# A change to a kernel

A Trainium2 kernel in raw Bass. Each change is traced through the code before it is run; then its result is given, and at the end why.

## The inputs

From the reference program:

~~~python
D_MODEL = 2048
BATCH = 1
SEQ = 512
DEPTH = 1
HEAD_DIM = 128
N_FOX_HEADS = 8
N_NSA_HEADS = 8
N_NSA_KV_HEADS = 2
NSA_GROUP = N_NSA_HEADS // N_NSA_KV_HEADS
FOX_WIDTH = N_FOX_HEADS * HEAD_DIM
NSA_WIDTH = N_NSA_HEADS * HEAD_DIM
NSA_KV_WIDTH = N_NSA_KV_HEADS * HEAD_DIM
MIX_WIDTH = FOX_WIDTH + NSA_WIDTH
N_BRANCH = 3
CMP_BLOCK = 32
CMP_STRIDE = 16
SEL_BLOCK = 64
N_SEL = 8
WINDOW = 512
Q_BLOCK = 128
N_BUCKETS = 32
MAX_DISTANCE = 128
D_FF = -(-(8 * D_MODEL) // (3 * 256)) * 256
N_MOD = 6
IN_SPLITS = (FOX_WIDTH, FOX_WIDTH, FOX_WIDTH, N_FOX_HEADS, NSA_WIDTH,
             N_BRANCH * NSA_KV_WIDTH, N_BRANCH * NSA_KV_WIDTH, N_BRANCH * N_NSA_HEADS)
IN_WIDTH = 3 * FOX_WIDTH + N_FOX_HEADS + NSA_WIDTH + 2 * N_BRANCH * NSA_KV_WIDTH + N_BRANCH * N_NSA_HEADS
SCALE = HEAD_DIM ** -0.5
EPS = 1e-6
NEG = -1e30
FORCE = 1e6
kernel_name = 'hymba_fox_nsa_adaln_block'
_drawn_inputs = setup_inputs
def setup_inputs(seed: int = 0) -> dict:
    key = jax.random.key(seed)
    ks = jax.random.split(key, 20)
    nrm = lambda k, shape, sc: jax.random.normal(k, shape, jnp.float32) * sc
    gain = lambda k, shape: 1.0 + 0.02 * jax.random.normal(k, shape, jnp.float32)
    return {
        'x': nrm(ks[0], (BATCH, SEQ, D_MODEL), 1.0),
        'c': nrm(ks[1], (BATCH, D_MODEL), 1.0),
        'ada_w': nrm(ks[2], (DEPTH, D_MODEL, N_MOD * D_MODEL), 0.02),
        'ada_b': nrm(ks[3], (DEPTH, N_MOD * D_MODEL), 0.02),
        'norm1_gain': gain(ks[4], (DEPTH, D_MODEL)),
        'norm2_gain': gain(ks[5], (DEPTH, D_MODEL)),
        'w_in': nrm(ks[6], (DEPTH, D_MODEL, IN_WIDTH), D_MODEL ** -0.5),
        'fox_f_bias': jax.random.uniform(ks[7], (DEPTH, N_FOX_HEADS), jnp.float32, 1.0, 4.0),
        'fox_q_gain': gain(ks[8], (DEPTH, HEAD_DIM)),
        'fox_k_gain': gain(ks[9], (DEPTH, HEAD_DIM)),
        'nsa_q_gain': gain(ks[10], (DEPTH, HEAD_DIM)),
        'nsa_k_gain': gain(ks[11], (DEPTH, N_BRANCH, HEAD_DIM)),
        'nsa_cmp_pos': nrm(ks[12], (DEPTH, 2, CMP_BLOCK, HEAD_DIM), 0.1),
        'nsa_cmp_w1': nrm(ks[13], (DEPTH, 2, CMP_BLOCK * HEAD_DIM, HEAD_DIM), (CMP_BLOCK * HEAD_DIM) ** -0.5),
        'nsa_cmp_w2': nrm(ks[14], (DEPTH, 2, HEAD_DIM, HEAD_DIM), HEAD_DIM ** -0.5),
        'rel_bias': nrm(ks[15], (N_BUCKETS, N_NSA_HEADS), 0.1),
        'mix_out_gain': gain(ks[16], (DEPTH, MIX_WIDTH)),
        'w_out': nrm(ks[17], (DEPTH, MIX_WIDTH, D_MODEL), MIX_WIDTH ** -0.5),
        'ffn_w_gate': nrm(ks[18], (DEPTH, D_MODEL, D_FF), D_MODEL ** -0.5),
        'ffn_w_up': nrm(jax.random.fold_in(ks[18], 1), (DEPTH, D_MODEL, D_FF), D_MODEL ** -0.5),
        'ffn_w_down': nrm(ks[19], (DEPTH, D_FF, D_MODEL), D_FF ** -0.5),
    }
def setup_inputs(seed=0):
    import zlib
    import numpy as np
    out = dict(_drawn_inputs(seed))
    spreads = {}
    factors = {'norm1_gain': 7.249,
     'norm2_gain': 4.745,
     'fox_q_gain': 8.0,
     'fox_k_gain': 8.0,
     'nsa_q_gain': 8.0,
     'nsa_k_gain': 8.0,
     'rel_bias': 6.188,
     'mix_out_gain': 5.473}
    for name, (base, spread) in spreads.items():
        noise = np.random.default_rng([zlib.crc32(name.encode()), seed]).standard_normal(out[name].shape)
        drawn = base * np.exp(spread * noise) if base else spread * noise
        out[name] = jnp.asarray(drawn.astype(out[name].dtype))
    for name, factor in factors.items():
        out[name] = (out[name] * factor).astype(out[name].dtype)
    return out
~~~

## The kernel

This version passes the check below. Parts that the changes do not touch are left out, as marked.

~~~python
from contextlib import ExitStack
import numpy as np
import concourse.bass as bass
from concourse import mybir
F32 = mybir.dt.float32
F32R = mybir.dt.float32r
BF16 = mybir.dt.bfloat16
ALU = mybir.AluOpType
ACT = mybir.ActivationFunctionType
AX = mybir.AxisListType
P = 128
S = 512
ST = S // P
D = 2048
KT = D // P
NH = 8
DFF = 5632
NBUCKET, MAXDIST = 32, 128
CB, CS = 32, 16
NCMP = (S - CB) // CS + 1
SCALE = P ** -0.5
EPS = 1e-6
NEG = -1e30
C_FQ, C_FV, C_FF, C_NQ, C_NK = 0, 2048, 3072, 3080, 4104
C_NV = C_NK + 768
C_NG = C_NV + 768
NSMALL = 32
CK = 2
CW = 512
NSTAGE, NW = 4, 2
GCH = KT // CK
G_OUT, G_FF = 11, 15
NFB = DFF // CW
NREV, NFWD = 640, 992
R_C, R_N1, R_N2, R_MIX, R_FQ, R_FK, R_NQ, R_NK = 0, 16, 32, 48, 64, 65, 66, 67
NPAR = 70
TS = (3, 2, 1, 0)
S_AT = {3: (0, 0), 2: (1, 0), 1: (2, 0), 0: (2, 256)}
T_AT = {0: (3, 0), 1: (4, 0), 3: (4, 384), 2: (5, 0)}
T_SB = {0: 0, 1: 512, 3: 896, 2: 1024}
P_SB = {3: 0, 2: 512, 1: 896, 0: 1152}
ACW = 256
ADA_STEPS = 128
def ada_plan():
    plan = {}
    for groups, first in ((range(2, 6), 0), (range(6, 11), ADA_STEPS // 2)):
        slots = [(g, j) for g in groups for j in range(GCH)]
        if first == 0:
            plan.update({slot: range(0) for slot in slots[:2]})
            slots = slots[2:]
        n = ADA_STEPS // 2
        for i, slot in enumerate(slots):
            plan[slot] = range(first + i * n // len(slots), first + (i + 1) * n // len(slots))
    return plan
def hybrid_layer(nc, A, out):
    with ExitStack() as ctx:
        base = (nc.sbuf_base + 63) // 64 * 64
        RH, RQ = base, base + 65536
        RW = RQ + 57344
        RX = RW + 32768
        RM = RX + 32768
        def at(name, shape, dt, offset):
            return nc.alloc_sbuf_tensor_at(name, shape, dt, offset=offset)
        def sem(name):
            return ctx.enter_context(nc.semaphore(name))
# ... lines 66 to 119 left out
        def small(name, shape, dt=F32):
            nonlocal m
            size = 2 if dt == BF16 else 4
            for n in shape[1:]:
                size *= n
            t = at(name, shape, dt, m)
            m += (size + 31) // 32 * 32
            return t
# ... lines 128 to 159 left out
        onehot = at("onehot", [NBUCKET + 1, NREV + NFWD], F32, RM + 2048)
        line = at("line", [NH, NREV + NFWD], F32, RM + 2048 + 6656)
        diag = at("diag", [P, ST, P], F32, RX + 24576)
        w2 = at("w2", [P, 2, P], F32, RX + 29184)
        hid = at("hid", [P, 2, 2 * NCMP], F32, RX + 30208)
        hid2 = at("hid2", [P, 2, 2 * NCMP], F32, RX + 30720)
        PS = ctx.enter_context(nc.psum_tensor("PS", [P, 8, S], F32))
        xT_d = nc.dram_tensor("xT_d", [P, KT * S], F32, kind="Internal").ap()
        line_d = nc.dram_tensor("line_d", [NH, NREV + NFWD], F32, kind="Internal").ap()
        consts = sem("consts")
        par_in, lines_in, small_in = sem("par_in"), sem("lines_in"), sem("small_in")
        x_in = [sem(f"x_in{t}") for t in range(ST)]
        first_in = [sem(f"ada_first_in{b}") for b in range(4)]
        par_t, par_done, act_s, dve_s = sem("par_t"), sem("par_done"), sem("act_self"), sem("dve_self")
        exp_c = sem("exp_c")
        first_acc = sem("first_acc")
        line_pe, line_sb, line_out = sem("line_pe"), sem("line_sb"), sem("line_out")
        xt_pe, xt_sb, xt_out = sem("xt_pe"), sem("xt_sb"), sem("xt_out")
        rx_done, diag_done, rb_pe, xn_done = sem("rx_done"), sem("diag_done"), sem("rb_pe"), sem("xn_done")
        mod_pe, mod_ready, part_out, small_out = sem("mod_pe"), sem("mod_ready"), sem("part_out"), sem("small_out")
        h_full, h_hi, h_lo = sem("h_full"), sem("h_hi"), sem("h_lo")
        ws_hi, ws_lo, small_pe = sem("ws_hi"), sem("ws_lo"), sem("small_pe")
        gates_e, z_done, fexp, forget_ready, gates_ready, gates_pe, gates_nat = (sem(n) for n in (
            "gates_exp", "z_done", "forget_exp", "forget_ready", "gates_ready", "gates_pe", "gates_nat"))
        stage_in = [sem(f"stage_in{b}") for b in range(NSTAGE)]
        split_in = [sem(f"split_in{b}") for b in range(NSTAGE)]
        w_hi, w_lo, w_used = sem("w_hi"), sem("w_lo"), sem("w_used")
        tile_done = sem("tile_done")
        bank_free = [sem(f"bank_free{b}") for b in range(8)]
        evac, sq_done, sq_split, ss_pe, ln_done, r_done, norm_done = (sem(n) for n in (
            "evac", "sq_done", "sq_split", "ss_pe", "ln_done", "r_done", "norm_done"))
        ada_in = [sem(f"ada_in{b}") for b in range(3)]
        ada_acc = sem("ada_acc")
        sel_ready, ready_small = sem("sel_ready"), sem("ready_small")
        s_pe, s_max, s_exp, p_done, t_pe, t_act, t_dve, o_pe, o_sb, o_ssq, ss_acc = (sem(n) for n in (
            "scores_pe", "scores_max", "scores_exp", "probs_done", "transposed_pe", "transposed_act",
            "transposed_dve", "out_pe", "out_sb", "out_squared", "squares_summed"))
        w1_in, w2_in = [sem(f"w1_in{i}") for i in range(8)], sem("w2_in")
        rel_in = [sem(f"rel_in{h}") for h in range(NH)]
        unf, hid_pe, hid_exp, hid_done, kcv_pe, kc_copied, kc_sq, kc_ss, kc_r, kc_ready, vc_ready = (
            sem(n) for n in ("unfolded", "hid_pe", "hid_exp", "hid_done", "kcv_pe",
                             "kc_copied", "kc_squared", "kc_ss", "kc_r", "kc_ready", "vc_ready"))
        sc_pe, sc_sub, sc_exp, pc_done, pct_pe, pct_sb = (sem(n) for n in (
            "cmp_scores", "cmp_shifted", "cmp_exp", "cmp_probs", "cmp_transposed", "cmp_transposed_sb"))
        pv_done, ry_ln, rh_ln, kc_ln = (sem(n) for n in ("pv_done", "ry_ln", "rh_ln", "kc_ln"))
        flip_pe, flip_sb, cmpb_in = sem("flip_pe"), sem("flip_sb"), sem("cmpb_in")
        mod2_pe, mod2_done = sem("mod2_pe"), sem("mod2_done")
        y_full, y_hi, y_lo = sem("y_full"), sem("y_hi"), sem("y_lo")
        ssy_pe, ry_done = sem("ssy_pe"), sem("ry_done")
        xT_in = [sem(f"xT_in{i}") for i in range(4)]
        x1_sq, x1_acc = sem("x1_sq"), sem("x1_acc")
        ssh_pe, rh_done, h2_t, h2_hi, h2_lo = sem("ssh_pe"), sem("rh_done"), sem("h2_t"), sem("h2_hi"), sem("h2_lo")
        g_hi, g_lo, pool_s = sem("g_hi"), sem("g_lo"), sem("pool_self")
        fin_pe, fin_sb, fin_last = sem("fin_pe"), sem("fin_sb"), sem("fin_last")
        out_sent = [sem(f"out_sent{b}") for b in range(2)]
        plan = ada_plan()
        w_in, w_o = A["w_in"][0], A["w_out"][0]
        w_in_t = w_in.rearrange("(k p) n -> p k n", p=P)
        ada_t = A["ada_w"][0].rearrange("(k p) n -> k p n", p=P)
        def group_cols(g):
            if g < 4:
                return [(C_FQ + CW * g, CW)]
            if g < 6:
                return [(C_FV + CW * (g - 4), CW)]
            if g < 8:
                return [(C_NQ + CW * (g - 6), CW)]
            if g == 8:
                return [(C_NK + 256, CW)]
            if g == 9:
                return [(C_NK, 256), (C_NV, 256)]
            return [(C_NV + 256, CW)]
        NATURAL = (4, 5, 10)
        NORMED = (0, 1, 2, 3, 6, 7, 8)
# ... lines 233 to 246 left out
        def gain_of(g, t):
            r = R_FQ if g < 2 else R_FK if g < 4 else R_NQ if g < 8 else R_NK + 1 + t // 2
            return par[:, r:r + 1]
        def bank(g, t):
            return 4 * (g % 2) + t
        def uses(g):
            return 1 + g // 2
        def normed_before(g):
            return 4 * sum(x < g for x in NORMED)
        def parts(t):
            return P_SB[t], P * (t + 1)
        UF = NH
        def await_tile(eng, g, t):
            if t < 3:
                eng.wait_ge(tile_done, 3 * g + t + 1)
            else:
                eng.wait_ge(w_used, GCH * (g + 1) if g else 2 * GCH - 1)
        def await_ff(eng, t, tiles, chunks):
            if t < 3:
                eng.wait_ge(tile_done, tiles + t + 1)
            else:
                eng.wait_ge(w_used, chunks)
# ... lines 269 to 272 left out
        def _(sp):
# ... lines 274 to 285 left out
            def free_stage(c):
                if c >= NSTAGE:
                    sp.wait_ge(w_lo, c - NSTAGE + 1)
# ... lines 289 to 307 left out
            def ada(a):
                if a >= 3:
                    sp.wait_ge(ada_acc, a - 2)
                comp, k, half = 2 + a // 32, a % 32 // 2, a % 2
                c0 = D * comp + 1024 * half
                sp.dma_start(ada_ring[:, a % 3, :], ada_t[k, :, c0:c0 + 1024]).then_inc(ada_in[a % 3], 16)
            def project_in(g):
                for j in range(GCH):
# ... lines 316 to 333 left out
                    if g == 2 and j == 1:
                        sp.dma_start(xT_d, xt0[:, :, :].rearrange("p k s -> p (k s)")).then_inc(xt_out, 16)
                        sp.wait_ge(h_lo, KT)
                        sp.wait_ge(line_out, 16)
                    if g != 6 or j >= NSTAGE:
                        for a in plan[g, j]:
                            ada(a)
# ... lines 341 to 360 left out
            for g in range(G_OUT, G_FF):
                for j in range(GCH):
# ... lines 363 to 365 left out
                    sp.dma_start(stage[:, c % NSTAGE, :, :],
                                 w_o_t[:, CK * j:CK * j + CK, c0:c0 + CW]).then_inc(stage_in[c % NSTAGE], 16)
                    if g == G_OUT and j == GCH - 1 or g == G_OUT + 1 and j < 3:
                        i = (j + 1) % GCH
                        sp.wait_ge(y_full, KT)
# ... lines 371 to 375 left out
            def columns(w, i, c):
                for j in range(GCH):
                    sp.wait_ge(w_lo, c + j - NSTAGE + 1)
                    sp.dma_start(stage[:, j % NSTAGE, :, :],
                                 w[:, CK * j:CK * j + CK, bass.ds(CW * i, CW)]).then_inc(stage_in[j % NSTAGE], 16)
            def rows_of_down(i, c):
                for j in range(GCH):
                    sp.wait_ge(w_lo, c + j - NSTAGE + 1)
                    c0 = CW * (j // 2)
                    sp.dma_start(stage[:, j % NSTAGE, :, :],
                                 down_w[:, bass.ds(4 * i + CK * (j % 2), CK), c0:c0 + CW]
                                 ).then_inc(stage_in[j % NSTAGE], 16)
# ... lines 388 to 411 left out
        def _(pe):
# ... lines 413 to 427 left out
                last.then_inc(xt_pe, 1)
            pe.wait_ge(lines_in, 32)
            n = (NREV + NFWD) // 4
            for b in range(4):
                pe.wait_ge(xt_sb, 8 + b + 1)
                mm(PS[0:NH, b, 0:n], relb[:, :], onehot[:, n * b:n * (b + 1)], start=True, stop=True).then_inc(line_pe, 1)
            pe.wait_ge(diag_done, ST)
            pe.wait_ge(xt_sb, KT)
            for t in range(ST):
                last = mm(PS[:, 7, P * t:P * (t + 1)], ones[:, :], diag[:, t, :], start=True, stop=True)
            last.then_inc(rb_pe, 1)
            def columns_tile(b, slot, kk, t, k, start, stop, rhi=None, rlo=None):
                cols = slice(P * t, P * (t + 1))
                rhi = hhi[:, k, :] if rhi is None else rhi
                rlo = hlo[:, k, :] if rlo is None else rlo
                mm(PS[:, b, :], whi[:, slot, kk, cols], rhi, start=start, stop=False)
                mm(PS[:, b, :], whi[:, slot, kk, cols], rlo, start=False, stop=False)
                return mm(PS[:, b, :], wlo[:, slot, kk, cols], rhi, start=False, stop=stop)
            def tokens_tile(b, slot, kk, t, k, start, stop):
                rows = slice(P * t, P * (t + 1))
                mm(PS[:, b, :], hhi[:, k, rows], whi[:, slot, kk, :], start=start, stop=False)
                mm(PS[:, b, :], hhi[:, k, rows], wlo[:, slot, kk, :], start=False, stop=False)
                return mm(PS[:, b, :], hlo[:, k, rows], whi[:, slot, kk, :], start=False, stop=stop)
            def first_groups():
                def shift_and_scale(j):
                    pe.wait_ge(first_acc, KT * (j + 1))
                    if j == 0:
                        pe.wait_ge(bank_free[7], 1)
                    if j >= 2:
                        pe.wait_ge(part_out, j - 1)
                    for n in range(2 * CK):
                        for half in range(2):
                            last = mm(PS[:, 7, n:n + 1], acc_first[:, half, P * n:P * (n + 1)], ones[:, 0:1],
                                      start=half == 0, stop=half == 1)
                    last.then_inc(mod_pe, 1)
                shift_and_scale(0)
                for j in range(GCH):
                    for g in range(2):
                        pe.wait_ge(w_lo, 2 * j + g + 1)
                        for t in range(4):
                            b = 4 * g + t
                            if j == 0 and b < 7:
                                pe.wait_ge(bank_free[b], 1)
                            if b == 7:
                                pe.wait_ge(mod_ready, min(j + 2, GCH))
                            alone = b == 7 and j < GCH - 1
                            if b == 7 and j == GCH - 1:
                                pe.wait_ge(part_out, GCH - 1)
                                mm(PS[:, 7, :], ident[:, :], partial[:, :], start=True, stop=False)
                            for kk in range(CK):
                                k = CK * j + kk
                                if b == 0:
                                    pe.wait_ge(h_lo, k + 1)
                                start = b != 7 and k == 0 or alone and kk == 0
                                last = columns_tile(b, g, kk, t, k, start, (kk == CK - 1) if alone else k == KT - 1)
                            if j == GCH - 1 and t < 3:
                                last.then_inc(tile_done, 1)
                        last.then_inc(w_used, 1)
                        if g == 0 and j < GCH - 1:
                            shift_and_scale(j + 1)
            def small_columns():
                pe.wait_ge(ws_lo, 1)
                pe.wait_ge(bank_free[7], uses(3))
                for k in range(KT):
                    mm(PS[0:NSMALL, 7, :], wsmall_hi[:, k, :], hhi[:, k, :], start=(k == 0), stop=False)
                    mm(PS[0:NSMALL, 7, :], wsmall_hi[:, k, :], hlo[:, k, :], start=False, stop=False)
                    last = mm(PS[0:NSMALL, 7, :], wsmall_lo[:, k, :], hhi[:, k, :], start=False, stop=(k == KT - 1))
                last.then_inc(small_pe, 1)
            def gemm(c, first_bank, free, tile, chunks=GCH, mid=None, mid_at=3, before=None, guard=None):
                for j in range(chunks):
                    pe.wait_ge(w_lo, c + j + 1)
                    for t in range(4):
                        if j == 0:
                            pe.wait_ge(bank_free[first_bank + t], free)
                            if t == 3 and guard is not None:
                                guard()
                        for kk in range(CK):
                            k = CK * j + kk
                            if before is not None and t == 0:
                                before(k)
                            last = tile(first_bank + t, j % NW, kk, t, k, k == 0, k == CK * chunks - 1)
                        if j == chunks - 1 and t < 3:
                            last.then_inc(tile_done, 1)
                    last.then_inc(w_used, 1)
                    if mid is not None and j == mid_at:
                        mid()
            def squares(g):
                for t in range(4):
                    n = normed_before(g) + t + 1
                    pe.wait_ge(sq_split, n)
                    mm(PS[:, bank(g, t), :], ones_r[:, :], sq_hi[:, t, :], start=True, stop=False)
                    mm(PS[:, bank(g, t), :], ones_r[:, :], sq_lo[:, t, :], start=False, stop=True).then_inc(ss_pe, 1)
            def project_in(g):
                mid = (lambda: squares(g - 1)) if g - 1 in NORMED and g != 6 else None
                gemm(GCH * g, bank(g, 0), uses(g), tokens_tile if g in NATURAL else columns_tile, mid=mid, mid_at=4,
                     guard=(lambda: pe.wait_ge(small_out, 1)) if g == 3 else None)
            def scores(u, q_of, k_of, bias=None):
                for i, t in enumerate(TS):
                    if u not in (0, UF):
                        pe.wait_ge(s_exp if u < UF else s_max, 4 * (u - 1) + (i + 1 if i < 2 else 4))
                    b, c0 = S_AT[t]
                    n = P * (t + 1)
                    o = PS[:, b, c0:c0 + n]
                    last = mm(o, q_of(t), k_of(n), start=True, stop=bias is None)
                    if bias is not None:
                        last = bias(o, t, n)
                    last.then_inc(s_pe, 1)
            def transposes(u):
                if u >= 1:
                    pe.wait_ge(t_act, 2 * u)
                    pe.wait_ge(t_dve, u)
                for i, t in enumerate(TS):
                    pe.wait_ge(p_done, 4 * u + i + 1)
                    for kb in range(t + 1):
                        b, c0 = T_AT[kb]
                        c0 += P * (t - kb)
                        c1 = parts(t)[0] + P * kb
                        last = tr(PS[:, b, c0:c0 + P], prob[u % 2][:, c1:c1 + P], ident[:, :])
                    last.then_inc(t_pe, 1)
            def values(u, v_of, start, stop):
                pe.wait_ge(t_act, 2 * (u + 1))
                pe.wait_ge(t_dve, u + 1)
                for kb in range(4):
                    n = S - P * kb
                    last = mm(PS[:, 6, P * kb:S], v_of(kb), probT[u % 2][:, T_SB[kb]:T_SB[kb] + n],
                              start=start and kb == 0, stop=stop and kb == 3)
                return last
            first_groups()
            squares(0)
            for g in range(2, 6):
                project_in(g)
                if g == 2:
                    small_columns()
            pe.wait_ge(sel_ready, 1)
            pe.wait_ge(forget_ready, 3)
            pe.wait_ge(gates_ready, 1)
            for b in range(8):
                pe.wait_ge(bank_free[b], uses(6 + b // 4))
            pe.wait_ge(norm_done, 16)
            for t in range(ST):
                last = tr(PS[:, 7, NSMALL * t:NSMALL * (t + 1)], fl2[:, P * t:P * (t + 1)],
                          ident[0:NSMALL, 0:NSMALL])
            last.then_inc(gates_pe, 1)
            def fox_scores(h):
                def bias(o, t, n):
                    mm(o, sel[:, h, :], cumb[:, 0:n], start=False, stop=False)
                    return mm(o[:, n - P:n], identb[:, :], maskb[:, :], start=False, stop=True)
                scores(h, lambda t: fq[:, h, P * t:P * (t + 1)], lambda n: fk[:, h, 0:n], bias)
            fox_scores(0)
            for h in range(NH + 1):
                if h + 1 < NH:
                    fox_scores(h + 1)
                if h >= 2:
                    pe.wait_ge(o_sb, h - 1)
                if h >= 1:
                    values(h - 1, lambda kb, h=h - 1: fv[:, kb, P * h:P * (h + 1)], True, True).then_inc(pv_done, 1)
# ... lines 584 to 592 left out
            def fox_mean():
                pe.wait_ge(ss_acc, NH)
                pe.wait_ge(gates_nat, 1)
                pe.wait_ge(mod2_done, 1)
                mm(PS[:, 7, :], ones[:, :], ssf[:, :], start=True, stop=True).then_inc(ssy_pe, 1)
            gemm(GCH * 6, 0, uses(6), columns_tile, mid=fox_mean)
            pe.wait_ge(o_sb, NH)
            pe.wait_ge(ry_done, 1)
            for g in range(7, 11):
# ... lines 602 to 609 left out
            def nsa_scores(h, win):
                kv = h // 4
                scores(UF + 2 * h + win, lambda t: nq[:, h, P * t:P * (t + 1)],
                       lambda n: nk[:, 2 * win + kv, 0:n])
            def cmp_scores(h):
# ... lines 615 to 627 left out
                last.then_inc(sc_pe, 1)
            pe.wait_ge(norm_done, 28)
            nsa_scores(0, 0)
            pe.wait_ge(unf, 4)
# ... lines 632 to 647 left out
            def cmp_key_squares():
                pe.wait_ge(kc_sq, 1)
                pe.wait_ge(vc_ready, 1)
                mm(PS[:, 6, 64:64 + 2 * NCMP], ones[:, :], hid2[:, 0, :], start=True, stop=True).then_inc(kc_ss, 1)
            for step in range(2 * NH + 1):
# ... lines 653 to 656 left out
                if step >= 1:
                    h, win = divmod(step - 1, 2)
                    kv = h // 4
                    if win == 0 and h >= 1:
                        pe.wait_ge(o_sb, UF + h)
                    values(UF + step - 1, lambda kb, c0=2 * P * win + P * kv: nv[:, kb, c0:c0 + P],
                           win == 0, False).then_inc(pv_done, 1)
                    if win == 1:
                        pe.wait_ge(pct_sb, h + 1)
                        mm(PS[:, 6, :], vc[:, kv, :], probcT[:, :], start=False, stop=True).then_inc(o_pe, 1)
                if step < 2 * NH:
                    h, win = divmod(step, 2)
# ... lines 669 to 676 left out
            def nsa_mean():
                pe.wait_ge(ss_acc, 2 * NH)
                mm(PS[:, 0, :], ones[:, :], ssn[:, :], start=True, stop=True).then_inc(ssy_pe, 1)
            pe.wait_ge(o_sb, 2 * NH)
            for g in range(G_OUT, G_FF):
                if g == G_OUT + 1:
# ... lines 683 to 694 left out
            def down_tile(half):
                def tile(b, slot, kk, t, k, start, stop):
                    f = CK * half + kk
                    return columns_tile(b, slot, kk, t, k, half == 0 and kk == 0, half == 1 and kk == 1,
                                        ghi[:, f, :], glo[:, f, :])
                return tile
# ... lines 701 to 728 left out
            def by_token(dg, first):
                for t in range(4):
                    pe.wait_ge(bank_free[(0, 4, 0, 0)[dg] + t], final[dg])
                for t in range(ST):
                    b = first + t
                    if dg == 0:
                        pe.wait_ge(bank_free[b], final[1])
                    if dg in (1, 2):
                        pe.wait_ge(fin_sb, 4 * (dg - 1) + t + 1)
                    for d in range(4):
                        last = tr(PS[:, b, P * d:P * (d + 1)], xT[:, 4 * dg + d, P * t:P * (t + 1)], ident[:, :])
                    last.then_inc(fin_pe, 1)
# ... lines 741 to 750 left out
        def _(act):
# ... lines 752 to 773 left out
            def hi(c):
                if c // GCH == 9:
                    act.wait_ge(split_in[c % NSTAGE], 16 * (c % GCH // NSTAGE + 1))
                act.wait_ge(stage_in[c % NSTAGE], 16 * (c // NSTAGE + 1))
                if c >= NW:
                    act.wait_ge(w_used, c - NW + 1)
                f(whi[:, c % NW, :, :], stage[:, c % NSTAGE, :, :], ACT.Copy).then_inc(w_hi, 1)
            def hi_at(c, j):
                act.wait_ge(stage_in[j % NSTAGE], (c + j - j % NSTAGE) * 4 + 16)
                act.wait_ge(w_used, c + j - NW + 1)
                f(whi[:, j % NW, :, :], stage[:, j % NSTAGE, :, :], ACT.Copy).then_inc(w_hi, 1)
            def square_tiles(g, tiles=range(4)):
                for t in tiles:
                    n = normed_before(g) + t + 1
                    act.wait_ge(evac, n)
                    if n > 4:
                        act.wait_ge(norm_done, n - 4)
                    f(sq[:, t, :], PS[:, bank(g, t), :], ACT.Square).then_inc(sq_done, 1)
                    f(sq_hi[:, t, :], PS[:, bank(g, t), :], ACT.Square).then_inc(sq_done, 1)
            def norm_factors(g):
                for t in range(4):
                    n = normed_before(g) + t + 1
                    act.wait_ge(ss_pe, n)
                    if n > 4:
                        act.wait_ge(norm_done, n - 4)
                    b = bank(g, t)
                    f(rb[:, t, :], PS[:, b, :], ACT.Ln, bias=eps[:, :], scale=1.0 / P).then_inc(bank_free[b], 1)
                    act.wait_ge(bank_free[b], uses(g + 2))
                    f(rb[:, t, :], rb[:, t, :], ACT.Exp, scale=-0.5).then_inc(r_done, 1)
            def project_in(g):
                for j in range(2 if g in (2, 6) else 0, GCH):
# ... lines 805 to 816 left out
            for j in range(GCH):
                hi(2 * j)
                act.wait_ge(mod_ready, j + 1)
                for k in (2 * j, 2 * j + 1):
                    act.wait_ge(xn_done, k + 1)
# ... lines 822 to 834 left out
            def gates():
                act.wait_ge(small_pe, 1)
                f(fl2[:, :], PS[0:NSMALL, 7, :], ACT.Exp, scale=-1.0).then_inc(gates_e, 1)
                act.wait_ge(z_done, 1)
                f(fb[:, :], fb[:, :], ACT.Exp, scale=-1.0).then_inc(fexp, 1)
                act.wait_ge(fexp, 1)
                f(fb[:, :], fb[:, :], ACT.Ln, bias=ones[0:NH, 0:1]).then_inc(fexp, 1)
            for g in range(2, 6):
                project_in(g)
            def exp_tiles(u, tiles=range(ST)):
                for i in tiles:
                    t = TS[i]
                    fox = u < UF
                    b, c0 = S_AT[t]
                    p0, n = parts(t)
                    act.wait_ge(s_max, 4 * u + (4 if fox and i == 2 else i + 1))
                    if fox and u >= 2 and i == 0:
                        act.wait_ge(t_pe, 4 * (u - 1))
                    src = PS[:, b, c0:c0 + n] if fox else prob[u % 2][:, p0:p0 + n]
                    f(prob[u % 2][:, p0:p0 + n], src, ACT.Exp, bias=nmax[:, t:t + 1], scale=1.0 if fox else -1.0,
                      accum_out=psum_row[:, t:t + 1]).then_inc(s_exp, 1)
            def transposed_out(u, blocks):
                for kb in blocks:
                    if u >= 2:
                        act.wait_ge(pv_done, u - 1)
                    act.wait_ge(t_pe, 4 * u + (2 if kb == 2 else 4))
                    b = T_AT[kb][0]
                    n = S - P * kb if kb else S
                    f(probT[u % 2][:, T_SB[kb]:T_SB[kb] + n], PS[:, b, 0:n], ACT.Copy).then_inc(t_act, 1)
            def head_out(n, dst):
                if n < UF:
                    act.wait_ge(pv_done, n + 1)
                else:
                    act.wait_ge(o_pe, n - UF + 1)
                f(dst, PS[:, 6, :], ACT.Copy)
                if n >= 1:
                    act.wait_ge(ss_acc, n)
                f(o_sq[:, :], PS[:, 6, :], ACT.Square).then_inc(o_sb, 1)
            def mean_factor(n, b, dst, width):
                act.wait_ge(ssy_pe, n)
                f(dst[:, :], PS[:, b, :], ACT.Ln, bias=eps[:, :], scale=1.0 / width).then_inc(ry_ln, 1)
                act.wait_ge(ry_ln, n)
                f(dst[:, :], dst[:, :], ACT.Exp, scale=-0.5).then_inc(ry_done, 1)
# ... lines 878 to 903 left out
            def mixed_hi(k):
                act.wait_ge(y_full, k + 1)
                f(hhi[:, k, :], (fq if k < NH else nq)[:, k % NH, :], ACT.Copy).then_inc(y_hi, 1)
# ... lines 907 to 931 left out
            def square_x1(g):
                for t in range(4):
                    n = 4 * (g - G_OUT) + t
                    act.wait_ge(bank_free[bank(g, t)], uses(g + 2))
                    if n >= 4:
                        act.wait_ge(x1_acc, n - 3)
                    f(x1_sqt[:, t, :], xT[:, n, :], ACT.Square).then_inc(x1_sq, 1)
# ... lines 939 to 956 left out
            def silu_tiles(tiles, chunks):
                for t in range(4):
                    await_ff(act, t, tiles, chunks)
                    f(silu_g[:, t, :], PS[:, 4 + t, :], ACT.Silu).then_inc(bank_free[4 + t], 1)
            def high_of_g(i):
                for t in range(4):
                    act.wait_ge(bank_free[t], uses(16) + 3 * i + 1)
                    f(ghi[:, t, :], gfull[:, t, :], ACT.Copy).then_inc(g_hi, 1)
# ... lines 965 to 988 left out
        def _(dve):
            v = nc.vector
            own = [0]
            def then(ins):
                own[0] += 1
                ins.then_inc(dve_s, 1)
                dve.wait_ge(dve_s, own[0])
# ... lines 996 to 1010 left out
            def lo(c):
                dve.wait_ge(w_hi, c + 1)
                v.tensor_tensor(wlo[:, c % NW, :, :], stage[:, c % NSTAGE, :, :], whi[:, c % NW, :, :].bitcast(F32),
                                ALU.subtract).then_inc(w_lo, 1)
            def h_low(k):
                dve.wait_ge(h_hi, k + 1)
                v.tensor_tensor(hlo[:, k, :], h1t[:, k % 4, :], hhi[:, k, :].bitcast(F32),
                                ALU.subtract).then_inc(h_lo, 1)
            def partial_out(j):
                dve.wait_ge(w_used, 2 * j + 2)
                if j == 0:
                    v.tensor_copy(partial[:, :], PS[:, 7, :]).then_inc(part_out, 1)
                else:
                    dve.wait_ge(part_out, j)
                    v.tensor_tensor(partial[:, :], PS[:, 7, :], partial[:, :], ALU.add).then_inc(part_out, 1)
            for j in range(GCH):
                for k in range(KT):
                    if k % 4 == 0:
                        dve.wait_ge(first_in[k // 4], 32 * (j + 1))
                    part = acc_first[:, k % 2, :]
                    src = ada_first[k // 4][:, k % 4, :, :].rearrange("p c n -> p (c n)")
                    if k < 2:
                        v.tensor_scalar(part, src, silu_c[:, k:k + 1], None, ALU.mult).then_inc(first_acc, 1)
                    else:
                        dve.wait_ge(first_acc, KT * j + k - 1)
                        v.scalar_tensor_tensor(out=part, in0=src, scalar=silu_c[:, k:k + 1], in1=part,
                                               op0=ALU.mult, op1=ALU.add).then_inc(first_acc, 1)
                    if k == 11 and j == 0:
                        dve.wait_ge(rb_pe, 1)
                        v.tensor_copy(ssf[:, :], PS[:, 7, :]).then_inc(bank_free[7], 1)
                    if k == 3 and j >= 1:
                        h_low(2 * j - 2)
                        h_low(2 * j - 1)
                    if k == 11 and j >= 2:
                        partial_out(j - 2)
                dve.wait_ge(mod_pe, j + 1)
                ks = slice(CK * j, CK * (j + 1))
                then(v.tensor_tensor(mod[:, 0:2, ks], PS[:, 7, 0:2 * CK].rearrange("p (c k) -> p c k", c=2),
                                     adab[:, 0:2 * KT].rearrange("p (c k) -> p c k", c=2)[:, :, ks], ALU.add))
                v.scalar_tensor_tensor(out=mod[:, 1, ks], in0=mod[:, 1, ks], scalar=1.0,
                                       in1=par[:, R_N1 + CK * j:R_N1 + CK * (j + 1)],
                                       op0=ALU.add, op1=ALU.mult).then_inc(mod_ready, 1)
            h_low(KT - 2)
            h_low(KT - 1)
            partial_out(GCH - 2)
            def lo_at(c, j):
                dve.wait_ge(w_hi, c + j + 1)
                v.tensor_tensor(wlo[:, j % NW, :, :], stage[:, j % NSTAGE, :, :], whi[:, j % NW, :, :].bitcast(F32),
                                ALU.subtract).then_inc(w_lo, 1)
            def ada(a):
                k, half = a % 32 // 2, a % 2
                part = acc[:, a // 32 % 2, 1024 * half:1024 * (half + 1)]
                dve.wait_ge(ada_in[a % 3], 16 * (a // 3 + 1))
                src = ada_ring[:, a % 3, :]
                if k == 0:
                    v.tensor_scalar(part, src, silu_c[:, 0:1], None, ALU.mult).then_inc(ada_acc, 1)
                else:
                    dve.wait_ge(ada_acc, a - 1)
                    v.scalar_tensor_tensor(out=part, in0=src, scalar=silu_c[:, k:k + 1], in1=part,
                                           op0=ALU.mult, op1=ALU.add).then_inc(ada_acc, 1)
            def tiles_out(g):
                for t in range(4):
                    await_tile(dve, g, t)
                    if g in NORMED:
                        v.tensor_scalar(tile_of(g, t), PS[:, bank(g, t), :], gain_of(g, t), None,
                                        ALU.mult).then_inc(evac, 1)
                    else:
                        v.tensor_copy(tile_of(g, t), PS[:, bank(g, t), :]).then_inc(bank_free[bank(g, t)], 1)
            def normalise(g):
                for t in range(4):
                    dve.wait_ge(r_done, normed_before(g) + t + 1)
                    v.tensor_tensor(tile_of(g, t), tile_of(g, t), rb[:, t, :], ALU.mult).then_inc(norm_done, 1)
            def mixed(k, low):
                y = (fq if k < NH else nq)[:, k % NH, :]
                if not low:
                    dve.wait_ge(ry_done, 1 if k < NH else 2)
                    v.scalar_tensor_tensor(out=y, in0=y, scalar=par[:, R_MIX + k:R_MIX + k + 1],
                                           in1=(ssf if k < NH else ssn)[:, :], op0=ALU.mult,
                                           op1=ALU.mult).then_inc(y_full, 1)
                else:
                    dve.wait_ge(y_hi, k + 1)
                    v.tensor_tensor(hlo[:, k, :], y, hhi[:, k, :].bitcast(F32), ALU.subtract).then_inc(y_lo, 1)
            def unfolded(i):
                b, kv = i // 2, i % 2
                row = nk[:, 4 + i, :]
                windows = bass.AP(tensor=row.tensor, offset=row.offset, ap=[row.ap[0], [1, CB], [CS, NCMP]])
                if i == 0:
                    dve.wait_ge(bank_free[7], uses(11))
                v.tensor_tensor(unfold[:, b, :, NCMP * kv:NCMP * (kv + 1)], windows,
                                cpos[:, CB * b:CB * (b + 1)].unsqueeze(2).to_broadcast([P, CB, NCMP]),
                                ALU.add).then_inc(unf, 1)
# ... lines 1102 to 1120 left out
            def forget_logits():
                dve.wait_ge(gates_e, 1)
                then(v.tensor_scalar(fl[0:NH, :], PS[0:NH, 7, :], fbias[:, :], None, ALU.add))
                dve.sem_inc(small_out, 1)
                then(v.tensor_scalar(fa[:, :], fl[0:NH, :], -1.0, None, ALU.mult))
                v.tensor_tensor(fb[:, :], fl[0:NH, :], fa[:, :], ALU.max).then_inc(z_done, 1)
            def forget_gates():
                dve.wait_ge(z_done, 1)
                then(v.tensor_scalar(fa[:, :], fl[0:NH, :], 0.0, None, ALU.min))
                dve.wait_ge(fexp, 2)
                then(v.tensor_tensor(fa[:, :], fb[:, :], fa[:, :], ALU.subtract))
                then(v.memset(fb[:, :], 1.0))
                then(v.tensor_tensor_scan(fl[0:NH, :], fb[:, :], fa[:, :], 0.0, ALU.mult, ALU.add))
                dve.wait_ge(sel_ready, 1)
                v.tensor_copy(cumb[0:NH, :], fl[0:NH, :]).then_inc(forget_ready, 1)
                dve.wait_ge(forget_ready, 1)
# ... lines 1137 to 1141 left out
            def branch_gates():
                then(v.tensor_scalar(fl2[:, :], fl2[:, :], 1.0, None, ALU.add))
                v.reciprocal(fl2[:, :], fl2[:, :]).then_inc(gates_ready, 1)
# ... lines 1145 to 1154 left out
            def score_tile(u, i, h):
                t = TS[i]
                b, c0 = S_AT[t]
                n = P * (t + 1)
                dve.wait_ge(s_pe, 4 * u + (i + 1 if i < 2 else 4))
                if u >= 2 and i == 0:
                    dve.wait_ge(t_pe, 4 * (u - 1))
                src = PS[:, b, c0:c0 + n]
                if u < UF:
                    v.tensor_reduce(nmax[:, t:t + 1], src, AX.X, ALU.max, negate=True).then_inc(s_max, 1)
                else:
                    p0 = P_SB[t]
                    v.tensor_tensor_reduce(out=prob[u % 2][:, p0:p0 + n], in0=src, in1=rel[:, h, P * (3 - t):S],
                                           scale=-1.0, scalar=3e38, op0=ALU.add, op1=ALU.min,
                                           accum_out=nmax[:, t:t + 1]).then_inc(s_max, 1)
            def prob_tile(u, i, gate_of):
                t = TS[i]
                p0, n = parts(t)
                dve.wait_ge(s_exp, 4 * u + i + 1)
                then(v.reciprocal(rinv[:, t:t + 1], psum_row[:, t:t + 1]))
                v.tensor_scalar(prob[u % 2][:, p0:p0 + n], prob[u % 2][:, p0:p0 + n], rinv[:, t:t + 1], gate_of(t),
                                ALU.mult, ALU.mult if gate_of(t) is not None else ALU.bypass).then_inc(p_done, 1)
            def transposed_out(u):
                if u >= 2:
                    dve.wait_ge(pv_done, u - 1)
                dve.wait_ge(t_pe, 4 * u + 3)
                v.tensor_copy(probT[u % 2][:, T_SB[1]:T_SB[1] + S], PS[:, 4, :]).then_inc(t_dve, 1)
            def unit_scores(u, h, gate_of, out=None):
                score_tile(u, 0, h)
                score_tile(u, 1, h)
                prob_tile(u, 0, gate_of)
                score_tile(u, 2, h)
                score_tile(u, 3, h)
                prob_tile(u, 1, gate_of)
                prob_tile(u, 2, gate_of)
                prob_tile(u, 3, gate_of)
                if out is not None:
                    transposed_out(out)
# ... lines 1193 to 1212 left out
            def gate_at(h, branch):
                return lambda t: gate[:, t, NH + 3 * h + branch:NH + 3 * h + branch + 1]
# ... lines 1215 to 1232 left out
            def cmp_probs(h):
                dve.wait_ge(sc_pe, h + 1)
                s = PS[:, 7, 0:ST * NSMALL].rearrange("p (t n) -> p t n", t=ST)[:, :, 0:NCMP]
                then(v.tensor_reduce(cmax[:, :], s, AX.X, ALU.max))
                if h >= 1:
                    dve.wait_ge(pct_pe, h)
                v.tensor_tensor(probc[:, :, 0:NCMP], s, cmax[:, :].unsqueeze(2).to_broadcast([P, ST, NCMP]),
                                ALU.subtract).then_inc(sc_sub, 1)
                n = 4 * h
                then(v.tensor_tensor(mod[:, 4 + n // KT, n % KT:n % KT + 4], PS[:, 7, 128 + n:132 + n],
                                     adab[:, 4 * KT + n:4 * KT + n + 4], ALU.add))
            def cmp_weights(h):
                dve.wait_ge(sc_exp, h + 1)
                then(v.tensor_reduce(csum[:, :], probc[:, :, 0:NCMP], AX.X, ALU.add))
                then(v.reciprocal(csum[:, :], csum[:, :]))
                then(v.tensor_tensor(csum[:, :], csum[:, :], gate[:, :, NH + 3 * h], ALU.mult))
                then(v.tensor_tensor(csum[:, :], csum[:, :], rowok[:, :], ALU.mult))
                v.tensor_tensor(probc[:, :, 0:NCMP], probc[:, :, 0:NCMP],
                                csum[:, :].unsqueeze(2).to_broadcast([P, ST, NCMP]), ALU.mult).then_inc(pc_done, 1)
# ... lines 1252 to 1316 left out
            def silu_times_up(i, c, tiles=range(4)):
                for t in tiles:
                    await_ff(dve, t, 3 * (G_FF + 1) + 18 * i, c + GCH)
                    v.tensor_tensor(gfull[:, t, :], PS[:, t, :], silu_g[:, t, :], ALU.mult).then_inc(bank_free[t], 1)
            def low_of_g(i, tiles=range(4)):
                for t in tiles:
                    dve.wait_ge(g_hi, 4 * i + t + 1)
                    v.tensor_tensor(glo[:, t, :], gfull[:, t, :], ghi[:, t, :].bitcast(F32),
                                    ALU.subtract).then_inc(g_lo, 1)
            def down_out(dg, tiles, chunks, first=None):
                for t in range(4):
                    n = 4 * dg + t
                    await_ff(dve, t, tiles + 3 * dg, chunks + 2 * dg + 2)
                    b = (4 * (dg % 2) if first is None else first) + t
                    v.scalar_tensor_tensor(out=xT[:, n, :], in0=PS[:, b, :], scalar=mod[:, 5, n:n + 1],
                                           in1=xT[:, n, :], op0=ALU.mult, op1=ALU.add).then_inc(bank_free[b], 1)
# ... lines 1333 to 1365 left out
        def _(pool):
            g = nc.gpsimd
            done = [0]
            def then(ins):
                done[0] += 1
                ins.then_inc(pool_s, 1)
                pool.wait_ge(pool_s, done[0])
# ... lines 1373 to 1398 left out
            def squares_low(group):
                for t in range(4):
                    n = normed_before(group) + t + 1
                    pool.wait_ge(sq_done, 2 * n)
                    g.tensor_tensor(sq_lo[:, t, :], sq[:, t, :], sq_hi[:, t, :].bitcast(F32),
                                    ALU.subtract).then_inc(sq_split, 1)
            squares_low(0)
            squares_low(1)
# ... lines 1407 to 1409 left out
            for q in range(3):
                last = g.affine_select(out=sel[:, :, :], in_=sel[:, :, :], pattern=[[-1, NH], [0, P]],
                                       compare_op=ALU.not_equal, fill=1.0, base=-32 * q, channel_multiplier=1)
                if q < 2:
                    then(last)
            last.then_inc(sel_ready, 1)
            def sum_squares(n, dst):
                pool.wait_ge(o_sb, n + 1)
                if n % NH == 0:
                    g.tensor_copy(dst[:, :], o_sq[:, :]).then_inc(ss_acc, 1)
                else:
                    pool.wait_ge(ss_acc, n)
                    g.tensor_tensor(dst[:, :], dst[:, :], o_sq[:, :], ALU.add).then_inc(ss_acc, 1)
            squares_low(2)
            squares_low(3)
# ... lines 1425 to 1434 left out
_INS = ['x', 'c', 'ada_w', 'ada_b', 'norm1_gain', 'norm2_gain', 'w_in', 'fox_f_bias', 'fox_q_gain', 'fox_k_gain',
        'nsa_q_gain', 'nsa_k_gain', 'nsa_cmp_pos', 'nsa_cmp_w1', 'nsa_cmp_w2', 'rel_bias', 'mix_out_gain', 'w_out',
        'ffn_w_gate', 'ffn_w_up', 'ffn_w_down']
def bucket_onehot():
    d = np.concatenate([S - 1 - np.arange(NREV), np.arange(NFWD) - (S - 1)])
    exact = NBUCKET // 2
    n = np.maximum(d, 1).astype(np.float64)
    large = exact + (np.log(n / exact) / np.log(MAXDIST / exact) * (NBUCKET - exact)).astype(np.int64)
    b = np.where(d < exact, d, np.minimum(large, NBUCKET - 1))
    b = np.where(d < 0, NBUCKET, b)
    return (np.arange(NBUCKET + 1)[:, None] == b[None, :]).astype(np.float32)
def kernel(**inputs):
# ... lines 1447 to 1452 left out
    for name, a in given.items():
        arrays[f"in_{name}"] = a
        aps[name] = nc.dram_tensor(f"in_{name}", a.shape, mybir.dt.from_np(a.dtype), kind="ExternalInput").ap()
    out = nc.dram_tensor("out_0", (1, S, D), F32, kind="ExternalOutput").ap()
# ... lines 1457 to 1460 left out
~~~

## The check

Each version is built for the chip and then run in the instruction-level simulator with its race detector on. The run must end, and the outputs must be finite and agree with the reference within bounds. A version can fail by a data race, a semaphore race, a deadlock, NaN or inf, wrong values, a read of memory that it has not written, or a refusal by the build. The simulator fills memory that was never written with NaN and refuses most reads of bytes that still belong to an earlier tile.

## Change 1, to the kernel above

~~~diff
--- before.py
+++ after.py
@@ -186,14 +186,14 @@
         w_hi, w_lo, w_used = sem("w_hi"), sem("w_lo"), sem("w_used")
         tile_done = sem("tile_done")
         bank_free = [sem(f"bank_free{b}") for b in range(8)]
-        evac, sq_done, sq_split, ss_pe, ln_done, r_done, norm_done = (sem(n) for n in (
-            "evac", "sq_done", "sq_split", "ss_pe", "ln_done", "r_done", "norm_done"))
+        evac, sq_done, sq_split, ss_pe, r_done, norm_done = (sem(n) for n in (
+            "evac", "sq_done", "sq_split", "ss_pe", "r_done", "norm_done"))
         ada_in = [sem(f"ada_in{b}") for b in range(3)]
         ada_acc = sem("ada_acc")
-        sel_ready, ready_small = sem("sel_ready"), sem("ready_small")
-        s_pe, s_max, s_exp, p_done, t_pe, t_act, t_dve, o_pe, o_sb, o_ssq, ss_acc = (sem(n) for n in (
+        sel_ready = sem("sel_ready")
+        s_pe, s_max, s_exp, p_done, t_pe, t_act, t_dve, o_pe, o_sb, ss_acc = (sem(n) for n in (
             "scores_pe", "scores_max", "scores_exp", "probs_done", "transposed_pe", "transposed_act",
-            "transposed_dve", "out_pe", "out_sb", "out_squared", "squares_summed"))
+            "transposed_dve", "out_pe", "out_sb", "squares_summed"))
         w1_in, w2_in = [sem(f"w1_in{i}") for i in range(8)], sem("w2_in")
         rel_in = [sem(f"rel_in{h}") for h in range(NH)]
         unf, hid_pe, hid_exp, hid_done, kcv_pe, kc_copied, kc_sq, kc_ss, kc_r, kc_ready, vc_ready = (
@@ -454,7 +454,7 @@
                     if j == 0:
                         pe.wait_ge(bank_free[7], 1)
                     if j >= 2:
-                        pe.wait_ge(part_out, j - 1)
+                        pe.wait_ge(part_out, j - 1 if j < GCH - 1 else j)
                     for n in range(2 * CK):
                         for half in range(2):
                             last = mm(PS[:, 7, n:n + 1], acc_first[:, half, P * n:P * (n + 1)], ones[:, 0:1],
@@ -469,7 +469,7 @@
                             if j == 0 and b < 7:
                                 pe.wait_ge(bank_free[b], 1)
                             if b == 7:
-                                pe.wait_ge(mod_ready, min(j + 2, GCH))
+                                pe.wait_ge(mod_ready, j + 2 if j < GCH - 2 else j + 1)
                             alone = b == 7 and j < GCH - 1
                             if b == 7 and j == GCH - 1:
                                 pe.wait_ge(part_out, GCH - 1)
@@ -483,7 +483,7 @@
                             if j == GCH - 1 and t < 3:
                                 last.then_inc(tile_done, 1)
                         last.then_inc(w_used, 1)
-                        if g == 0 and j < GCH - 1:
+                        if g == 0 and j < GCH - 2 or g == 1 and j == GCH - 2:
                             shift_and_scale(j + 1)
             def small_columns():
                 pe.wait_ge(ws_lo, 1)
@@ -1043,6 +1043,8 @@
                         h_low(2 * j - 1)
                     if k == 11 and j >= 2:
                         partial_out(j - 2)
+                if j == GCH - 1:
+                    partial_out(j - 1)
                 dve.wait_ge(mod_pe, j + 1)
                 ks = slice(CK * j, CK * (j + 1))
                 then(v.tensor_tensor(mod[:, 0:2, ks], PS[:, 7, 0:2 * CK].rearrange("p (c k) -> p c k", c=2),
@@ -1052,7 +1054,6 @@
                                        op0=ALU.add, op1=ALU.mult).then_inc(mod_ready, 1)
             h_low(KT - 2)
             h_low(KT - 1)
-            partial_out(GCH - 2)
             def lo_at(c, j):
                 dve.wait_ge(w_hi, c + j + 1)
                 v.tensor_tensor(wlo[:, j % NW, :, :], stage[:, j % NSTAGE, :, :], whi[:, j % NW, :, :].bitcast(F32),
~~~

### Trace

1. The hunks, in order.
 - Semaphores: `ln_done`, `ready_small` and `o_ssq` are no longer allocated, and the string tuples shrink with them.
 - `shift_and_scale`: the wait on `part_out` becomes `j - 1 if j < GCH - 1 else j`. It guards bank 7, columns 0:4.
 - `first_groups`, b == 7: the wait on `mod_ready` becomes `j + 2 if j < GCH - 2 else j + 1`.
 - `first_groups`, call site: `shift_and_scale(7)` moves from after g = 0 of j = 6 to after g = 1 of j = 6.
 - DVE loop: `partial_out(j - 1)` is added in the trip j = 7, before `mod_pe`.
 - DVE after the loop: `partial_out(GCH - 2)` is removed.

2. Unpacking. The first statement has the six names evac, sq_done, sq_split, ss_pe, r_done, norm_done and six strings. The second has ten names, s_pe to ss_acc, and ten strings, "scores_pe" to "squares_summed". `sel_ready = sem("sel_ready")` is a single assignment, so no tuple is mis-bound.

3. Are the removed names still used? `norm_factors` orders its Ln and Exp by `bank_free[b]`, not by `ln_done`. `head_out` increments `o_sb` after the Square, and `sum_squares` waits on `o_sb`, so `o_ssq` has no role there. `ready_small` appears in no printed line. Some act, pool and dve lines are left out, and a use there would be a NameError at build. The printed producers and consumers of these quantities form complete chains without the three names, so a small residual risk remains.

4. First trips of PE. GCH = 8, KT = 16, CK = 2. `shift_and_scale(0)` waits `first_acc` 16 and `bank_free[7]` 1. At j = 0, g = 0 raises `w_used` to 1, then `g == 0 and j < 6` holds and `shift_and_scale(1)` runs with no `part_out` wait. Bank 7 then waits `mod_ready` 2 and is written by tile b = 7, and `w_used` becomes 2. All values equal those of the old version.

5. Middle trip, j = 5. After g = 0, `shift_and_scale(6)` runs: 5 < 6 holds. It waits `first_acc` 112 and `part_out` 5, since 6 < 7 gives j - 1. `partial_out(4)` supplies that at k == 11 of DVE trip 6. Tile b = 7 waits `mod_ready` 7, which DVE trip 6 gives after `mod_pe` 7. Then `w_used` = 12. Unchanged.

6. Trip j = 6 on PE. g = 0 ends with `w_used` 13 and no shift call, as 6 < 6 is false and the second clause needs g = 1. For b == 7 the wait is j + 1 = 7. Is the earlier content of bank 7 read by then? The last contents were those of `shift_and_scale(6)`, read by the DVE `tensor_tensor` of trip 6, before the instruction that makes `mod_ready` 7; `then` has waited for that read. The lower value is exactly sufficient. The partial of j = 5 had been overwritten by nothing unread, either?

7. That question needs care: the partial of j = 5 is in bank 7 after `w_used` 12, and `partial_out(5)` runs only at DVE trip 7, k == 11. In the old version, `shift_and_scale(7)` waited for `part_out` 6, so b = 7 of j = 6 was protected in PE program order. In the new version no shift call sits between b = 7 of j = 5 and b = 7 of j = 6. `mod_ready` 7 is reached in DVE trip 6, before `partial_out(5)`. At trip 6 DVE ran `partial_out(4)`, so `part_out` is only 5.

8. Do other PE waits between the two writes imply `part_out` 6? They are: `w_lo` 13 and 14; `h_lo` 13 and 14 at b = 0 of j = 6; and `mod_ready` 7. `h_lo` 13 and 14 come from `h_low(12)` and `h_low(13)`, issued at k == 3 of DVE trip 7. `partial_out(5)` is issued at k == 11 of the same trip, eight accumulation steps later. So `h_lo` 14 precedes `part_out` 6 and does not imply it. `w_lo` 14 follows from `w_hi` 14, and `hi(13)` waits only `w_used` 12 and its stage; the issuer of the low halves in this phase is in lines left out, but no printed wait there touches `part_out`.

9. Timing after `h_lo` 14. PE runs g = 0 of j = 6 (4 tiles × 2 kk × 3 matmuls = 24 of N = 512) and b = 4, 5, 6 (18 more), then b = 7. DVE meanwhile runs k = 4 to 11, eight `scalar_tensor_tensor` operations, each gated by `first_in` at k = 4 and 8, then `partial_out(5)`. The width of `part` is the CK × 2 × 128 = 512 columns that the mod matmuls slice at `P * n` for n to 3. No semaphore relates the two streams.

10. Consequence. The b = 7 tile of j = 6, with `alone` true and `start` true at kk = 0, overwrites all 512 columns of bank 7. The DVE `tensor_tensor(partial, PS[:, 7, :], partial)` of `partial_out(5)` reads the same bank with no order against it. By the Trainium skill's PSUM page, a TensorE write and a VectorE read of one bank and quadrant must be kept apart by a semaphore, so this is a hazard even where the values survive. If the read comes late, the j = 5 partial is lost and the j = 6 partial is counted twice.

11. Does `partial_out(5)`'s own wait help? It waits `w_used` 12, which orders it after the write of j = 5 only. `part_out` 7 at `shift_and_scale(7)` comes after the b = 7 tile of j = 6, too late. Nothing closes it.

12. Deadlock. `shift_and_scale(7)` waits `first_acc` 128 and `part_out` 7. DVE trip 7 ends its k loop at 128, then `partial_out(6)` waits `w_used` 14, which PE raised just before the call. Then DVE waits `mod_pe` 8. PE's `w_used` 14 needs `h_lo` 14 (DVE k == 3) and `mod_ready` 7. No cycle shows; the moved call itself is ordered.

13. Last trip, j = 7. b == 7 waits `mod_ready` 8 and `part_out` 7, then the identity matmul restores `partial`. `h_low(14)` and `h_low(15)` follow `mod_ready` 8. This part is sound.

14. Forecast. The certain defect is the missing order between PE's bank 7 write in j = 6 and DVE's `partial_out(5)` read. It exists on every schedule as an unordered pair, and a race detector meets it before any output comparison. Wrong values rank second and depend on timing; a missing name in unseen lines ranks last.

Verdict before the run: it fails with a data race (chance of passing: 4 in 100).

### Result

The version failed with a data race.

~~~text
PsumBankConflict: PSUM bank conflict (core 0): PE WRITE(PS) and the earlier DVE READ(PS) both use PSUM bank 7, partitions 0-31, and nothing orders them: the earlier instruction is DVE instruction #171 and engine PE is only synchronized with DVE instructions through #162.
Prior Instruction I-9104 : DVE TensorTensor wait:S[part_out]>=5 out=[dt.float32@partial_61_set:[[512, 128], [1, 512]]] in=[dt.float32@PS_set+3584:[[4096, 128], [1, 512]], dt.float32@partial_61_set:[[512, 128], [1, 512]]] op=AluOpType.add  update:S[part_out]++1
Current Instruction I-1628 :  PE Matmult wait:S[mod_ready]>=7 out=[dt.float32@PS_set+3584:[[4096, 128], [1, 512]]] in=[dt.float32r@hhi_49_set+6144:[[8192, 128], [1, 512]], dt.float32r@whi_79_set+1408:[[2048, 128], [1, 128]]] start_tensor_calc=True stop_tensor_calc=False tile_size=(128, 128) tile_position=(0, 0) 
~~~

## Trying a fix

Steps 7 to 11 found it: DVE #171, waiting `part_out` 5, is `partial_out(5)`; the PE Matmult waiting `mod_ready` 7 is tile b = 7 of j = 6. PE covers DVE only through #162. That tile needs `part_out` 6 before its first write.

~~~diff
--- before.py
+++ after.py
@@ -471,4 +471,6 @@
                             if b == 7:
                                 pe.wait_ge(mod_ready, j + 2 if j < GCH - 2 else j + 1)
+                            if b == 7 and j == GCH - 2:
+                                pe.wait_ge(part_out, j)
                             alone = b == 7 and j < GCH - 1
                             if b == 7 and j == GCH - 1:
~~~

At j = 6 the wait is for 6, raised by `partial_out(5)`, so its read precedes the overwrite. It needs `w_used` 12 and DVE trip 7 through k = 11; the old kernel needed all of that trip with `w_used` at 13, so no cycle should appear. `partial_out(6)` waits `w_used` 14, hence raises 7 only afterwards. The left-out SP, ACT and Pool lines leave a small risk around the moved call. Chance of passing: 93 in 100.

The patched version passed the check.

The patched version was not run on a chip; the run confirms the order and that the moved call, `partial_out(6)` before `mod_pe` 8 and the removed semaphores work together with it. The patch cures the fault and adds only the missing order: the tile no longer overlaps the k loop of DVE trip 7 up to `partial_out(5)`. The whole change is kept.

## Why change 1 failed

Two engines may not use one PSUM bank and quadrant unless a semaphore orders them. The message reports a case of this rule, and the PSUM page of the Trainium skill adds that the chip does not arbitrate. Before the change, `shift_and_scale(7)` stood between the two halves of j = 6, so its wait for `part_out` 6 came before the b = 7 tile. The change moved the call, and the wait with it, to after that tile. A chip could report a collision or sum the wrong partial.

The trace in hindsight. The forecast of a data race was right. Steps 7 and 8 decided it. Step 6 is false where it says "The last contents were those of `shift_and_scale(6)`": in j = 5 the b = 7 tile is written after that call, so bank 7 held the j = 5 partial. The `mod_ready` value is "exactly sufficient" for the mod columns alone. Step 7 corrects this.

Step 9's 24 matmuls are the whole of g = 0, not what follows `h_lo` 14: that wait stands before k = 13 of b = 0, so three of them come before it and 21 after. Its eight operations fit the distance between the two DVE numbers of the message.

Step 3's doubt about removed names in left-out lines is settled, since the failing version was built and reached a conflict. Step 8 left the issuer of the `w_lo` increments open; the message settles that no wait had carried PE as far as the read. Step 12's finding that the moved call makes no cycle is borne out by the patched version, which keeps that call and ran to its end.

To carry over. When a call that carries a semaphore wait is moved past a write to the same PSUM bank, list every reader of that bank which the wait protected and check that another wait before the write still covers each, here `partial_out(5)` as well as the mod columns.
